# A change to a kernel

A Trainium2 kernel in Tile for eight cores. Each change is traced through the code before it is run; then its result is given, and at the end why.

## The reference

~~~python
import math
import jax, jax.numpy as jnp
from jax import lax
import numpy as np
D_MODEL = 1024
BATCH = 1
SEQ = 1024
DEPTH = 1
DEC_BATCH = 1
DEC_SEQ = 4096
PAST_LEN = 128
HEAD_DIM = 64
N_HEADS = 8
KV_HEADS = 2
GROUP = N_HEADS // KV_HEADS
D_ATTN = N_HEADS * HEAD_DIM
D_KV = KV_HEADS * HEAD_DIM
D_CONV = D_MODEL // 2
CONV_GROUPS = 8
D_MIX = D_ATTN + D_CONV
WINDOW = 128
BLOCK = 128
KEY_SPAN = BLOCK + 2 * WINDOW
CONV_K = 31
CONV_PAD = (CONV_K - 1) // 2
PROJ_WIDTH = D_ATTN + 2 * D_KV + D_ATTN + 2 * D_CONV + D_CONV
SPLITS = (D_ATTN, D_ATTN + D_KV, D_ATTN + 2 * D_KV, 2 * D_ATTN + 2 * D_KV,
          2 * D_ATTN + 2 * D_KV + 2 * D_CONV)
EPS = 1e-6
NEG = -1e30
kernel_name = "hymba_swa_conformer_encoder"
def rms_norm(x, g):
    xf = x.astype(jnp.float32)
    y = xf * lax.rsqrt(jnp.mean(xf * xf, axis=-1, keepdims=True) + EPS)
    return (y * g.astype(jnp.float32)).astype(x.dtype)
def layer_norm(x, g, b):
    xf = x.astype(jnp.float32)
    mu = jnp.mean(xf, axis=-1, keepdims=True)
    var = jnp.mean(jnp.square(xf - mu), axis=-1, keepdims=True)
    y = (xf - mu) * lax.rsqrt(var + EPS)
    return (y * g.astype(jnp.float32) + b.astype(jnp.float32)).astype(x.dtype)
def alibi_slopes(n):
    return jnp.asarray([2.0 ** (-8.0 * (h + 1) / n) for h in range(n)], dtype=jnp.float32)
def windowed_gqa(q, k, v, sink):
    B, L, H, Dh = q.shape
    nblk = L // BLOCK
    qb = q.reshape(B, nblk, BLOCK, KV_HEADS, GROUP, Dh)
    kp = jnp.pad(k, ((0, 0), (WINDOW, WINDOW), (0, 0), (0, 0)))
    vp = jnp.pad(v, ((0, 0), (WINDOW, WINDOW), (0, 0), (0, 0)))
    scale = 1.0 / math.sqrt(Dh)
    slopes = alibi_slopes(N_HEADS).reshape(KV_HEADS, GROUP)[:, :, None, None]
    sk = sink.astype(jnp.float32).reshape(KV_HEADS, GROUP)[:, :, None, None]
    qi_idx = jnp.arange(BLOCK)[:, None]
    kj_idx = jnp.arange(KEY_SPAN)[None, :]
    dist = qi_idx - kj_idx + WINDOW
    adist = jnp.abs(dist)
    bias = -slopes * adist.astype(jnp.float32)
    def one_block(i):
        qi = lax.dynamic_index_in_dim(qb, i, axis=1, keepdims=False)
        ki = lax.dynamic_slice_in_dim(kp, i * BLOCK, KEY_SPAN, axis=1)
        vi = lax.dynamic_slice_in_dim(vp, i * BLOCK, KEY_SPAN, axis=1)
        s = jnp.einsum('bqkgd,bskd->bkgqs', qi, ki,
                       preferred_element_type=jnp.float32) * scale + bias
        key_pos = i * BLOCK - WINDOW + kj_idx
        valid = (adist <= WINDOW) & (key_pos >= 0) & (key_pos < L)
        s = jnp.where(valid, s, NEG)
        m = jnp.maximum(jnp.max(s, axis=-1, keepdims=True), sk)
        p = jnp.exp(s - m)
        denom = jnp.sum(p, axis=-1, keepdims=True) + jnp.exp(sk - m)
        w = (p / denom).astype(v.dtype)
        return jnp.einsum('bkgqs,bskd->bqkgd', w, vi)
    out = lax.map(one_block, jnp.arange(nblk))
    return jnp.transpose(out, (1, 0, 2, 3, 4, 5)).reshape(B, L, H * Dh)
def conformer_conv(u, dw_w, dw_b, ln_g, ln_b):
    val, gate = jnp.split(u, 2, axis=-1)
    h = val * jax.nn.sigmoid(gate)
    h = lax.conv_general_dilated(h, dw_w[:, None, :], window_strides=(1,),
                                 padding=[(CONV_PAD, CONV_PAD)],
                                 dimension_numbers=('NWC', 'WIO', 'NWC'),
                                 feature_group_count=D_CONV) + dw_b
    h = layer_norm(h, ln_g, ln_b)
    return jax.nn.silu(h)
def hybrid_layer(x, norm_g, w_in, sink, dw_w, dw_b, ln_g, ln_b, w_out):
    B, L, _ = x.shape
    h = rms_norm(x, norm_g)
    proj = h @ w_in
    q, k, v, g_attn, u_conv, g_conv = jnp.split(proj, SPLITS, axis=-1)
    q = q.reshape(B, L, N_HEADS, HEAD_DIM)
    k = k.reshape(B, L, KV_HEADS, HEAD_DIM)
    v = v.reshape(B, L, KV_HEADS, HEAD_DIM)
    attn = windowed_gqa(q, k, v, sink)
    conv = conformer_conv(u_conv, dw_w, dw_b, ln_g, ln_b)
    mix = jnp.concatenate([attn * jax.nn.silu(g_attn),
                           conv * jax.nn.silu(g_conv)], axis=-1)
    return x + mix @ w_out
def trunk(x, norm_g, w_in, attn_sink, dw_w, dw_b, conv_ln_g, conv_ln_b, w_out, final_g):
    for l in range(DEPTH):
        x = hybrid_layer(x, norm_g[l], w_in[l], attn_sink[l], dw_w[l], dw_b[l],
                         conv_ln_g[l], conv_ln_b[l], w_out[l])
    return rms_norm(x, final_g)
def setup_float32(seed: int = 0) -> dict:
    key = jax.random.key(0)
    ks = jax.random.split(key, 12)
    f32 = jnp.float32
    x_prompt = jax.random.normal(ks[0], (BATCH, SEQ, D_MODEL), f32)
    x_sample = jax.random.normal(ks[1], (DEC_BATCH, DEC_SEQ, D_MODEL), f32)
    norm_g = 1.0 + 0.02 * jax.random.normal(ks[2], (DEPTH, D_MODEL), f32)
    w_in = jax.random.normal(ks[3], (DEPTH, D_MODEL, PROJ_WIDTH), f32) * D_MODEL ** -0.5
    attn_sink = 0.5 * jax.random.normal(ks[4], (DEPTH, N_HEADS), f32)
    dw_w = jax.random.normal(ks[5], (DEPTH, CONV_K, D_CONV), f32) * CONV_K ** -0.5
    dw_b = 0.02 * jax.random.normal(ks[6], (DEPTH, D_CONV), f32)
    conv_ln_g = 1.0 + 0.02 * jax.random.normal(ks[7], (DEPTH, D_CONV), f32)
    conv_ln_b = 0.02 * jax.random.normal(ks[8], (DEPTH, D_CONV), f32)
    w_out = jax.random.normal(ks[9], (DEPTH, D_MIX, D_MODEL), f32) * D_MIX ** -0.5
    final_g = 1.0 + 0.02 * jax.random.normal(ks[10], (D_MODEL,), f32)
    return {"x_prompt": x_prompt, "x_sample": x_sample, "norm_g": norm_g, "w_in": w_in,
            "attn_sink": attn_sink, "dw_w": dw_w, "dw_b": dw_b, "conv_ln_g": conv_ln_g,
            "conv_ln_b": conv_ln_b, "w_out": w_out, "final_g": final_g}
def reference_float32(x_prompt, x_sample, norm_g, w_in, attn_sink, dw_w, dw_b, conv_ln_g, conv_ln_b,
              w_out, final_g):
    y_prompt = trunk(x_prompt, norm_g, w_in, attn_sink, dw_w, dw_b, conv_ln_g, conv_ln_b,
                     w_out, final_g)
    y_sample = trunk(x_sample, norm_g, w_in, attn_sink, dw_w, dw_b, conv_ln_g, conv_ln_b,
                     w_out, final_g)
    return (y_prompt, y_sample)
_drawn_inputs = setup_float32
def setup_float32(seed=0):
    import zlib
    import numpy as np
    out = dict(_drawn_inputs(seed))
    spreads = {}
    factors = {'norm_g': 6.787,
     'attn_sink': 8.0,
     'dw_b': 18.662,
     'conv_ln_g': 34.932,
     'conv_ln_b': 35.617,
     'final_g': 8.497}
    for name, (base, spread) in spreads.items():
        noise = np.random.default_rng([zlib.crc32(name.encode()), seed]).standard_normal(out[name].shape)
        drawn = base * np.exp(spread * noise) if base else spread * noise
        out[name] = __import__('jax').numpy.asarray(drawn.astype(out[name].dtype))
    for name, factor in factors.items():
        out[name] = (out[name] * factor).astype(out[name].dtype)
    return out
def setup_inputs():
    return {k: jnp.asarray(v).astype(jnp.bfloat16) for k, v in setup_float32(0).items()}
def reference(**inputs):
    out = reference_float32(**{k: v.astype(jnp.float32) for k, v in inputs.items()})
    return jax.tree.map(lambda v: v.astype(jnp.bfloat16), out)
~~~

## The kernel

This version passes the check below.

~~~python
import numpy as np
from concourse import bass, mybir
from concourse.libnrt import PhysicalAddress
from concourse.replica_groups import get_dma_mask_from_physical, logical_to_physical_core_id
BF = mybir.dt.bfloat16
F32 = mybir.dt.float32
ACT = mybir.ActivationFunctionType
ALU = mybir.AluOpType
D = 1024
NB = 5
T = NB * 128
EPS = 1e-6
SEG = (0, 544)
PADT = 704
GROUPS = [list(range(8))]
def input_shard_spec():
    ax = ("core_a", "core_b", "hbm")
    return {"x_prompt": (None, ax, None), "x_sample": (None, ax, None)}
def _tables():
    q = np.arange(128)[:, None]
    j = np.arange(384)[None, :]
    dist = np.abs(q - j + 128)
    far = np.where(dist <= 128, dist, 1e33).astype(np.float32)
    stack = (np.arange(128)[:, None] % 32 == np.arange(32)[None, :]).astype(np.float32)
    ident = np.eye(128, dtype=np.float32)
    edge = np.zeros((8, 2), np.float32)
    edge[0, 0] = 1e33
    edge[7, 1] = 1e33
    return ident, far, stack, edge
def kernel(tc, ins, outs):
    nc = tc.nc
    V, G, A, PE, SP = nc.vector, nc.gpsimd, nc.scalar, nc.tensor, nc.sync
    ident_np, far_np, stack_np, edge_np = _tables()
    ident_d = nc.inline_tensor(ident_np, "k_ident")
    far_d = nc.inline_tensor(far_np, "k_far")
    stack_d = nc.inline_tensor(stack_np, "k_stack")
    edge_d = nc.inline_tensor(edge_np, "k_edge")
    w_in = ins["w_in"][0]
    w_out_d = ins["w_out"][0]
    pid = nc.partition_id()
    from contextlib import ExitStack
    from itertools import chain, repeat
    with ExitStack() as top:
        a = top.enter_context(tc.sbuf_pool(name="a", bufs=1))
        ov = top.enter_context(tc.sbuf_pool(name="ov", bufs=1))
        wk = top.enter_context(tc.sbuf_pool(name="wk", bufs=2))
        psum = top.enter_context(tc.psum_pool(name="ps", bufs=2))
        top.enter_context(tc.manual_schedule(engines={nc.gpsimd.engine}))
        x = a.tile([128, NB, D], BF, name="x")
        mixT = a.tile([128, 8, T], BF, name="mixT")
        w_out = a.tile([128, 8, D], BF, name="w_out")
        fg = a.tile([128, D], BF, name="fg")
        ident = a.tile([128, 128], BF, name="ident")
        mhalf = a.tile([128, 8], F32, name="mhalf")
        gate = a.tile([128, 8, T], BF, name="gate")
        qT = a.tile([128, 4, T], BF, name="qT")
        kv = a.tile([128, 2, 9, 128], BF, name="kv")
        def over(shape, dt, name, offset):
            return ov.tile(shape, dt, name=name, offset=offset)
        h2 = over([128, 4, PADT], BF, "h2", 97792)
        hT = over([128, 8, T], BF, "hT", 75264)
        identf = over([128, 128], F32, "identf", 74752)
        kvr = over([128, 10, 768], BF, "kvr", 54272)
        her = over([128, 10, 256], BF, "her", 16384)
        dw = over([32, 512], BF, "dw", 72704)
        V.memset(dw[:], 0.0)
        A.dma_start(out=identf[:], in_=ident_d[:, :])
        ng = a.tile([128, 8], BF, name="ng")
        G.dma_start(out=ng[:], in_=ins["norm_g"][0].rearrange("(k p) -> p k", p=128))
        for tb in range(4):
            SP.dma_start(out=x[:, tb, :], in_=ins["x_sample"][0, tb * 128:(tb + 1) * 128, :])
        SP.dma_start(out=x[:, 4, :], in_=ins["x_prompt"][0])
        w = {}
        offs = {"kv": (512, 256, 16384), "u": (1280, 1024, 0), "ga": (768, 512, 37888), "q": (0, 512, 21504),
                "gc": (2304, 512, 46080)}
        for name, (c0, n, off) in offs.items():
            w[name] = over([128, 8, n], BF, "w_" + name, off)
        pieces = [("q", 0, 512, 4), ("u", 512, 512, 2), ("u", 0, 512, 2), ("ga", 0, 512, 4),
                  ("gc", 0, 512, 8)]
        SP.dma_start(out=w["kv"][:], in_=w_in[:, 512:768].rearrange("(k p) n -> p k n", p=128))
        far = over([128, 384], F32, "far", 69632)
        SP.dma_start(out=far[:], in_=far_d[:, :])
        SP.dma_start(out=dw[0:31, :], in_=ins["dw_w"][0])
        prm = a.tile([128, 3, 4], BF, name="prm")
        for i, nm in enumerate(("dw_b", "conv_ln_g", "conv_ln_b")):
            SP.dma_start(out=prm[:, i, :], in_=ins[nm][0].rearrange("(b p) -> p b", p=128))
        sinkb = a.tile([128, 8], BF, name="sinkb")
        SP.dma_start(out=sinkb[:], in_=ins["attn_sink"][0:1, :].broadcast_to([128, 8]))
        stackf = a.tile([128, 32], F32, name="stackf")
        SP.dma_start(out=stackf[:], in_=stack_d[:, :])
        for name, h, m, kk in pieces:
            c0 = offs[name][0]
            for k in range(0, 8, kk):
                SP.dma_start(out=w[name][:, k:k + kk, h:h + m],
                             in_=w_in[k * 128:(k + kk) * 128, c0 + h:c0 + h + m].rearrange("(k p) n -> p k n", p=128))
        SP.dma_start(out=w_out[:], in_=w_out_d.rearrange("(k p) n -> p k n", p=128))
        V.memset(mhalf[:], -0.5)
        for s in (0, 9):
            V.memset(kvr[:, s, :], 0.0)
        V.memset(h2[:, :, 542:544], 0.0)
        V.memset(h2[:, :, 702:704], 0.0)
        he = a.tile([128, 4, 4, 16], BF, name="he")
        V.memset(he[:], 0.0)
        onesm = a.tile([128, 128], BF, name="onesm")
        V.memset(onesm[:], 1.0 / 512)
        ones1 = a.tile([128, 128], BF, name="ones1")
        V.memset(ones1[:], 1.0)
        V.tensor_copy(ident[:], identf[:])
        ngf = a.tile([128, 8], F32, name="ngf")
        V.tensor_copy(ngf[:], ng[:])
        ss = a.tile([128, NB], F32, name="ss")
        rr = a.tile([128, NB], F32, name="rr")
        kp = psum.tile([128, 512], F32, name="kp", tag="s", bufs=3)
        vp = psum.tile([128, 512], F32, name="vp", tag="s", bufs=3)
        kvp = psum.tile([128, 2, 128], F32, name="kvp", tag="s", bufs=3)
        xn, tp = {}, {}
        def square(tb):
            junk = wk.tile([128, D], BF, name="junk", tag="t1")
            A.activation(junk[:], x[:, tb, :], ACT.Square, scale=1.0 / 32, accum_out=ss[:, tb:tb + 1])
            G.tensor_scalar(ss[:, tb:tb + 1], ss[:, tb:tb + 1], EPS, 0.0, ALU.add, ALU.add)
            G.tensor_tensor(rr[:, tb:tb + 1], ss[:, tb:tb + 1], mhalf[:, 0:1], ALU.pow)
        def normed(tb):
            xn[tb] = wk.tile([128, D], BF, name="xn", tag="t2")
            V.tensor_scalar(xn[tb][:], x[:, tb, :], rr[:, tb:tb + 1], None, ALU.mult)
            tp[tb] = psum.tile([128, 8, 128], BF, name="tp", tag="t")
            for k in range(8):
                PE.transpose(tp[tb][:, k, :], xn[tb][:, k * 128:(k + 1) * 128], ident[:])
        def moved(tb):
            tok = slice(tb * 128, (tb + 1) * 128)
            V.tensor_tensor(hT[:, :, tok], tp[tb][:], ngf[:].unsqueeze(2).broadcast_to([128, 8, 128]), ALU.mult)
        def keys(tb):
            tok = slice(tb * 128, (tb + 1) * 128)
            ko = kp[:, tok] if tb < 4 else kvp[:, 0, :]
            vo = vp[:, tok] if tb < 4 else kvp[:, 1, :]
            for k in range(8):
                PE.matmul(ko, w["kv"][:, k, 0:128], hT[:, k, tok], start=k == 0, stop=k == 7)
            for k in range(8):
                PE.matmul(vo, hT[:, k, tok], w["kv"][:, k, 128:256], start=k == 0, stop=k == 7)
        dve_order = ExitStack()
        dve_order.enter_context(tc.manual_schedule(engines={nc.vector.engine}))
        with tc.manual_schedule(engines={nc.tensor.engine}):
            for tb in range(NB):
                square(tb)
            normed(0)
            normed(1)
            for tb in range(NB):
                moved(tb)
                if tb + 2 < NB:
                    normed(tb + 2)
                keys(tb)
        wq2 = over([128, 8, 4, 2, 64], BF, "wq2", 29696)
        for g in range(2):
            V.tensor_copy(wq2[:, :, :, g, :], w["q"][:, :, g * 256:(g + 1) * 256].rearrange("p k (i n) -> p k i n", i=4))
        A.copy(kv[:, 0, 1:5, :].rearrange("p b t -> p (b t)"), kp[:])
        A.copy(kv[:, 1, 1:5, :].rearrange("p b t -> p (b t)"), vp[:])
        A.copy(kv[:, :, 7, :], kvp[:])
        kve = a.tile([128, 2, 3, 128], BF, name="kve")
        for e, s in enumerate((7, 4, 1)):
            V.tensor_copy(kve[:, :, e, :], kv[:, :, s, :])
        edge = a.tile([128, 2], F32, name="edge")
        G.dma_start(out=edge[:], in_=edge_d[bass.ds(pid, 1), :].broadcast_to([128, 2]))
        G.dma_start(out=fg[:], in_=ins["final_g"][None, :].broadcast_to([128, D]))
        bias = [over([128, 8, 384], BF, "bias0", 85504), over([128, 8, 384], BF, "bias1", 91648),
                a.tile([128, 8, 384], BF, name="bias2"), a.tile([128, 8, 384], BF, name="bias3")]
        def build_bias(v):
            fv = far
            if v:
                fv = over([128, 384], F32, "farv%d" % v, 71168)
                G.tensor_copy(fv[:], far[:])
                if v & 1:
                    G.tensor_scalar(fv[:, 0:128], far[:, 0:128], edge[:, 0:1], 0.0, ALU.add, ALU.add)
                if v & 2:
                    G.tensor_scalar(fv[:, 256:384], far[:, 256:384], edge[:, 1:2], 0.0, ALU.add, ALU.add)
            for h in range(8):
                G.tensor_scalar(bias[v][:, h, :], fv[:], -(2.0 ** -(h + 1)), 0.0, ALU.mult, ALU.add)
        build_bias(0)
        with tc.collective(replica_groups=GROUPS, shared_outs=[kvr[:]], sems=1) as cc:
            inc = cc.remote_dma_broadcast_einops(kvr[:, 1:9, :], kve[:].rearrange("p a b c -> p (a b c)"),
                                                 remote_sem=cc.sems[0], repeat="R p f -> S p R f")
            cc.wait_inc(cc.sems[0], inc, acquire=[kvr[:]])
        prmf = a.tile([128, 3, 4], F32, name="prmf")
        hprm = a.tile([128, 3, 4], F32, name="hprm")
        sink = a.tile([128, 8], F32, name="sink")
        nsink = a.tile([128, 8], F32, name="nsink")
        stack = a.tile([128, 32], BF, name="stack")
        wst = a.tile([128, 16, 8], BF, name="wst")
        wc = a.tile([128, 128, 32], BF, name="wc")
        def params():
            V.tensor_copy(prmf[:], prm[:])
            V.tensor_scalar(hprm[:], prm[:], 0.5, None, ALU.mult)
            V.tensor_copy(sink[:], sinkb[:])
            V.tensor_scalar(nsink[:], sinkb[:], -1.0, None, ALU.mult)
            V.tensor_copy(stack[:], stackf[:])
            dwT = over([32, 16, 32], BF, "dwT", 73728)
            V.transpose(dwT[:].rearrange("p a b -> p (a b)"), dw[:])
            for j in range(4):
                V.tensor_scalar(wst[32 * j:32 * j + 32, :, :], dwT[:, :, j::4], 0.5, None, ALU.mult)
        def build_wc():
            G.tensor_tensor(wc[:], stack[:].unsqueeze(1).broadcast_to([128, 128, 32]),
                            wst[:].rearrange("p a k -> p (a k)").unsqueeze(2).broadcast_to([128, 128, 32]), ALU.mult)
        def banks(tags):
            while True:
                yield from tags
        def proj(wt, c0, big, small, late=False):
            for k in range(8):
                lhsT = wt[:, k, c0:c0 + 128]
                PE.matmul(big, lhsT, hT[:, k, 0:512], start=k == 0, stop=k == 7)
                if not late:
                    PE.matmul(small, lhsT, hT[:, k, 512:640], start=k == 0, stop=k == 7)
                yield
            if late:
                for k in range(8):
                    PE.matmul(small, wt[:, k, c0:c0 + 128], hT[:, k, 512:640], start=k == 0, stop=k == 7)
                yield
        BUFS = {"m": 2, "p": 1, "s": 3, "t": 2}
        def bank(tag):
            return psum.tile([128, 512], F32, name="bk_" + tag, tag=tag, bufs=BUFS[tag])
        def gates(nm, tags):
            pp = bank("p")
            o = 0 if nm == "ga" else 4
            for i in range(4):
                pb = bank(next(tags))
                yield from proj(w[nm], i * 128, pb[:], pp[:, i * 128:(i + 1) * 128], i == 0)
                tg = wk.tile([128, 512], BF, name="tg")
                A.activation(tg[:], pb[:], ACT.Tanh, scale=0.5)
                V.scalar_tensor_tensor(gate[:, o + i, 0:512], tg[:], 1.0, pb[:], ALU.add, ALU.mult)
            tg = wk.tile([128, 512], BF, name="tg")
            A.activation(tg[:], pp[:], ACT.Tanh, scale=0.5)
            V.scalar_tensor_tensor(gate[:, o:o + 4, 512:640], tg[:].rearrange("p (i t) -> p i t", i=4), 1.0,
                                   pp[:].rearrange("p (i t) -> p i t", i=4), ALU.add, ALU.mult)
        def drain(gen):
            for _ in gen:
                pass
        params()
        dve_order.close()
        def queries():
            qp = bank("p")
            for i in range(4):
                qb = bank("m")
                yield from proj(wq2[:].rearrange("p k i g n -> p k (i g n)"), i * 128, qb[:], qp[:, i * 128:(i + 1) * 128])
                A.mul(qT[:, i, 0:512], qb[:], 0.125)
            A.mul(qT[:, :, 512:640], qp[:].rearrange("p (i t) -> p i t", i=4), 0.125)
        bias_of = (bias[1], bias[0], bias[0], bias[2], bias[3])
        def attention(tb, fill, gated=True):
            bt = bias_of[tb]
            fill = iter(fill) if isinstance(fill, tuple) else repeat(fill)
            s0 = tb if tb < 4 else 6
            tok = slice(tb * 128, (tb + 1) * 128)
            nm_ = wk.tile([128, 8], F32, name="nm_")
            sm = wk.tile([128, 8], F32, name="sm")
            av = wk.tile([128, 8, 64], F32, name="av", bufs=1)
            def scores(i):
                ps = []
                for g in range(2):
                    sp_ = psum.tile([128, 384], F32, name="sp_", tag="s", bufs=3)
                    PE.matmul(sp_[:], qT[64 * g:64 * g + 64, i, tok],
                              kv[64 * g:64 * g + 64, 0, s0:s0 + 3, :].rearrange("p a t -> p (a t)"),
                              start=True, stop=True)
                    ps.append(sp_)
                out = []
                for g in range(2):
                    h = 4 * g + i
                    V.tensor_tensor_reduce(ps[g][:], ps[g][:], bt[:, h, :], -1.0, nsink[:, h:h + 1],
                                           ALU.add, ALU.min, nm_[:, h:h + 1])
                    p = wk.tile([128, 384], BF, name="p", bufs=4)
                    A.activation(p[:], ps[g][:], ACT.Exp, bias=nm_[:, h:h + 1], scale=-1.0, accum_out=sm[:, h:h + 1])
                    out.append(p)
                return out
            nxt = scores(0)
            yield next(fill)
            for i in range(4):
                cur = nxt
                if i < 3:
                    nxt = scores(i + 1)
                yield next(fill)
                ptv = psum.tile([128, 512], F32, name="ptv", tag="t", bufs=2)
                pt = ptv[:].bitcast(BF)
                for g in range(2):
                    for kb in range(3):
                        c = (g * 3 + kb) * 128
                        PE.transpose(pt[:, c:c + 128], cur[g][:, kb * 128:(kb + 1) * 128], ident[:])
                pts = wk.tile([128, 2, 3, 128], BF, name="pts")
                (V.tensor_copy if i % 2 else A.copy)(pts[:].rearrange("p g k t -> p (g k t)"), pt[:, 0:768])
                yield next(fill)
                if i == 3:
                    es = wk.tile([128, 8], F32, name="es")
                    V.tensor_tensor(es[:], nm_[:], sink[:], ALU.add)
                    A.activation(es[:], es[:], ACT.Exp)
                    den = wk.tile([128, 8], F32, name="den")
                    V.tensor_tensor(den[:], es[:], sm[:], ALU.add)
                    V.tensor_scalar(den[:], den[:], 0.5, None, ALU.mult)
                    rd = wk.tile([128, 8], F32, name="rd")
                    V.reciprocal(rd[:], den[:])
                for g in range(2):
                    for kb in range(3):
                        PE.matmul(ptv[:, 384 + 64 * g:448 + 64 * g], pts[:, g, kb, :],
                                  kv[:, 1, s0 + kb, 64 * g:64 * g + 64], start=kb == 0, stop=kb == 2)
                A.copy(av[:, i::4, :], ptv[:, 384:512].rearrange("p (g d) -> p g d", g=2))
            ao = wk.tile([128, 8, 64], BF, name="ao")
            V.tensor_tensor(ao[:], av[:], rd[:].unsqueeze(2).broadcast_to([128, 8, 64]), ALU.mult)
            yield 2 * next(fill)
            aoT = psum.tile([128, 4, 128], BF, name="aoT", tag="t", bufs=2)
            for i in range(4):
                PE.transpose(aoT[:, i, :], ao[:].rearrange("p h d -> p (h d)")[:, i * 128:(i + 1) * 128], ident[:])
            if gated:
                V.tensor_tensor(mixT[:, 0:4, tok], aoT[:], gate[:, 0:4, tok], ALU.mult)
            else:
                V.tensor_copy(mixT[:, 0:4, tok], aoT[:])
        hc = over([128, 4, T], BF, "hc", 97792)
        def conv_mm(pb, b, k, src):
            for q in range(4):
                PE.matmul(pb(slice(32 * q, 32 * q + 32)), wc[:, (4 * b + q) * 8 + k, :], src(st[:, b, q, :], 4 * k),
                          start=k == 0, stop=k == 7, tile_position=(0, 32 * q))
        def conv_a():
            for h in range(2):
                pb = bank("m")
                for b in (2 * h, 2 * h + 1):
                    o = b % 2 * 256
                    for k in range(8):
                        conv_mm(lambda r: pb[r, o:o + 256], b, k, lambda s_, c: s_[:, 128 + c:384 + c])
                        yield
                for b in (2 * h, 2 * h + 1):
                    o = b % 2 * 256
                    A.activation(hc[:, b, 0:256], pb[:, o:o + 256], ACT.Identity, bias=prmf[:, 0, b:b + 1])
        def conv_b():
            for b in range(4):
                pb = bank("m")
                for k in range(8):
                    conv_mm(lambda r: pb[r, 0:256].rearrange("p (a t) -> p a t", a=2), b, k,
                            lambda s_, c: s_[:, c:c + 512].rearrange("p (a t) -> p a t", a=4)[:, 0::3, :])
                    yield
                for k in range(8):
                    conv_mm(lambda r: pb[r, 256:384], b, k, lambda s_, c: s_[:, 544 + c:672 + c])
                    if k % 4 == 3:
                        yield
                A.activation(hc[:, b, 256:640], pb[:, 0:384], ACT.Identity, bias=prmf[:, 0, b:b + 1])
        rbs = a.tile([128, T], BF, name="rbs")
        def conv_norm(c0, c1, waits):
            n = c1 - c0
            for _ in range(waits[0]):
                yield
            pn = bank("p")
            for b in range(4):
                PE.matmul(pn[:, 0:n], onesm[:], hc[:, b, c0:c1], start=b == 0, stop=b == 3)
            sq = over([128, 4, n], BF, "sq%d" % c0, 81920)
            for b in range(4):
                V.tensor_tensor(hc[:, b, c0:c1], hc[:, b, c0:c1], pn[:, 0:n], ALU.subtract)
                (A.activation(sq[:, b, :], hc[:, b, c0:c1], ACT.Square) if b % 2 == 0 else
                 G.tensor_tensor(sq[:, b, :], hc[:, b, c0:c1], hc[:, b, c0:c1], ALU.mult))
            for _ in range(waits[1]):
                yield
            nb = n // 128
            for t in range(nb):
                for b in range(4):
                    PE.matmul(pn[:, n + t:n + t + 1], sq[:, b, t * 128:(t + 1) * 128], onesm[:, 0:1],
                              start=b == 0, stop=b == 3)
            ve = wk.tile([128, 8], F32, name="ve")
            V.tensor_scalar(ve[:, 0:nb], pn[:, n:n + nb], EPS, None, ALU.add)
            rs = wk.tile([128, 8], F32, name="rs")
            G.tensor_tensor(rs[:, 0:nb], ve[:, 0:nb], mhalf[:, 0:nb], ALU.pow)
            dg = wk.tile([128, 3, 128], BF, name="dg")
            for t in range(nb):
                V.tensor_scalar(dg[:, t, :], ident[:], rs[:, t:t + 1], None, ALU.mult)
            for _ in range(waits[2]):
                yield
            PE.matmul(pn[:, 0:n], ones1[:], dg[:, 0:nb, :].rearrange("p a t -> p (a t)"), start=True, stop=True)
            A.copy(rbs[:, c0:c1], pn[:, 0:n])
        def conv_out(h0, t0, n):
            z0 = wk.tile([128, 4, n], BF, name="z0", tag="t1")
            tz = wk.tile([128, 4, n], BF, name="tz", tag="t2")
            V.tensor_tensor(z0[:], hc[:, :, h0:h0 + n], rbs[:, h0:h0 + n].unsqueeze(1).broadcast_to([128, 4, n]), ALU.mult)
            for b in range(4):
                A.activation(tz[:, b, :], z0[:, b, :], ACT.Tanh, scale=hprm[:, 1, b:b + 1], bias=hprm[:, 2, b:b + 1])
                V.tensor_scalar(z0[:, b, :], z0[:, b, :], prmf[:, 1, b:b + 1], prmf[:, 2, b:b + 1], ALU.mult, ALU.add)
            for b in (0, 2):
                (G if b else V).tensor_tensor(z0[:, b:b + 2, :], z0[:, b:b + 2, :], gate[:, 4 + b:6 + b, t0:t0 + n], ALU.mult)
                V.scalar_tensor_tensor(mixT[:, 4 + b:6 + b, t0:t0 + n], tz[:, b:b + 2, :], 1.0, z0[:, b:b + 2, :],
                                       ALU.add, ALU.mult)
        ev = {1: (0, "e1"), 2: (16384, "e2"), 0: (32768, "e0"), 3: (49152, "e3"), 4: (65536, "e4")}
        cnt = [0]
        P2P = (1, 2, 0, 3, 4)
        def norm_b():
            yield from conv_norm(256, 640, (3, 11, 9))
            conv_out(256, 0, 128)
            conv_out(384, 384, 256)
        def along(g, h):
            for _ in g:
                next(h, None)
                yield 1
            drain(h)
        last = ExitStack()
        slots = {}
        def open_last():
            for tb in P2P:
                slots[tb] = over([128, 8, D], BF, ev[tb][1], ev[tb][0])
            slots["cc"] = last.enter_context(tc.collective(replica_groups=GROUPS,
                                                           shared_outs=[slots[tb][:] for tb in P2P], sems=2 * len(P2P)))
        def send(tb, o):
            every, cc = slots[tb], slots["cc"]
            for arm in tc.SwitchCoreId([mybir.EngineType.Pool], n=128):
                rank = arm.logical % 8
                root = arm.logical - rank
                dst = [logical_to_physical_core_id(root + r, arm.node_id_4) for r in range(8)]
                to = PhysicalAddress.from_phys(dst[0], node_id=arm.node_id_4)
                masks = [get_dma_mask_from_physical(d, dst[0]) for d in dst]
                if rank == 0:
                    cc.wait_entry_barrier(synchronizes=[every[:]])
                for sem, rows in parts(tb):
                    if rank:
                        cc.remote_dma(every[rows, rank, :], o[rows, :], remote_sem=cc.sems[sem], pid=to.pnc,
                                      routing_id=to.rid, dma_engine_mask=masks[rank])
                    else:
                        cc.wait_inc(cc.sems[sem], sum(m.bit_count() for m in masks[1:]), acquire=[every[rows]])
            return every
        def parts(tb):
            n = 2 * P2P.index(tb)
            return [(n, slice(0, 64)), (n + 1, slice(64, 128))]
        def output(tb, tg="m"):
            n_ = cnt[0] % 2
            cnt[0] += 1
            y = over([128, D], F32, "y%d" % tb, 85504 + 4096 * n_)
            o = over([128, D], BF, "o%d" % tb, 93696 + 2048 * n_)
            s2 = wk.tile([128, 4], F32, name="s2")
            ps = [bank(tg), bank(tg)]
            for k0 in (0, 4):
                for n in range(2):
                    for k in range(k0, k0 + 4):
                        PE.matmul(ps[n][:], mixT[:, k, tb * 128:(tb + 1) * 128], w_out[:, k, n * 512:(n + 1) * 512],
                                  start=k == 0, stop=k == 7)
                        yield
            for n in range(2):
                half = slice(n * 512, (n + 1) * 512)
                V.scalar_tensor_tensor(y[:, half], ps[n][:], 0.25, x[:, tb, half], ALU.mult, ALU.add)
                junk = wk.tile([128, 512], BF, name="junk2")
                A.activation(junk[:], y[:, half], ACT.Square, scale=1.0 / 32, accum_out=s2[:, n:n + 1])
            G.tensor_scalar(s2[:, 2:3], s2[:, 0:1], s2[:, 1:2], EPS, ALU.add, ALU.add)
            G.tensor_tensor(s2[:, 3:4], s2[:, 2:3], mhalf[:, 0:1], ALU.pow)
            V.scalar_tensor_tensor(o[:, 0:512], y[:, 0:512], s2[:, 3:4], fg[:, 0:512], ALU.mult, ALU.mult)
            A.activation(o[:, 512:1024], y[:, 512:1024], ACT.Copy, scale=s2[:, 3:4])
            V.tensor_tensor(o[:, 512:1024], o[:, 512:1024], fg[:, 512:1024], ALU.mult)
            every = send(tb, o)
            if tb < 4:
                dst = outs[1][0].rearrange("(r b p) f -> b p r f", r=8, b=4)[tb]
            else:
                dst = outs[0][0].rearrange("(r p) f -> p r f", r=8)
            SP.dma_start(out=dst[:, 0, :], in_=o[:], cond=pid == 0)
            for _, rows in parts(tb):
                SP.dma_start(out=dst[rows, 1:8, :], in_=every[rows, 1:8, :], cond=pid == 0)
        def mix(main, filler):
            for n in main:
                for _ in range(n):
                    next(filler, None)
        def seq(*gens):
            for g in gens:
                for _ in g:
                    yield 1
        for s in (0, 9):
            V.memset(her[:, s, :], 0.0)
        def conv_in():
            for b in range(4):
                if b % 2 == 0:
                    pp = bank("p")
                    pv = pp[:].rearrange("p (b e t) -> p b e t", b=2, e=2)
                gb, vb = bank("m"), bank("m")
                yield from proj(w["u"], 512 + b * 128, gb[:], pv[:, b % 2, 0, :], b % 2 == 0)
                tg = wk.tile([128, 512], BF, name="tg")
                A.activation(tg[:], gb[:], ACT.Tanh, scale=0.5)
                yield from proj(w["u"], b * 128, vb[:], pv[:, b % 2, 1, :])
                V.scalar_tensor_tensor(h2[:, b, 15:527], tg[:], 1.0, vb[:], ALU.add, ALU.mult)
                if b % 2:
                    tg = wk.tile([128, 512], BF, name="tg")
                    tp_ = tg[:, 0:256].rearrange("p (b t) -> p b t", b=2)
                    A.activation(tp_, pv[:, :, 0, :], ACT.Tanh, scale=0.5)
                    V.scalar_tensor_tensor(h2[:, b - 1:b + 1, 559:687], tp_, 1.0, pv[:, :, 1, :], ALU.add, ALU.mult)
            for e, o in enumerate((559, 15, 687 - 15, 527 - 15)):
                V.tensor_copy(he[:, :, e, 0:15], h2[:, :, o:o + 15])
        top.enter_context(tc.manual_schedule(engines={nc.tensor.engine}))
        f = chain(queries(), conv_in())
        for _ in range(9):
            next(f)
        mix(attention(1, (8, 4, 4, 4, 4, 3, 3, 3, 3, 3), False), f)
        coll = ExitStack()
        cc = coll.enter_context(tc.collective(replica_groups=GROUPS, shared_outs=[her[:]], sems=1))
        build_bias(1)
        kvr6 = kvr[:].rearrange("p s (a e t) -> p s a e t", a=2, e=3)
        G.tensor_copy(kv[:, :, 0, :], kvr6[:, bass.ds(pid, 1), :, 1, :].squeeze(1))
        G.tensor_copy(kv[:, :, 6, :], kvr6[:, bass.ds(pid, 1), :, 0, :].squeeze(1))
        G.tensor_copy(kv[:, :, 5, :], kvr6[:, bass.ds(pid + 2, 1), :, 2, :].squeeze(1))
        G.tensor_copy(kv[:, :, 8, :], kvr6[:, bass.ds(pid + 2, 1), :, 0, :].squeeze(1))
        build_bias(3)
        mix(chain(attention(2, 3, False), attention(0, 3, False)), f)
        drain(f)
        build_wc()
        inc = cc.remote_dma_broadcast_einops(her[:, 1:9, :], he[:].rearrange("p a b c -> p (a b c)"),
                                             remote_sem=cc.sems[0], repeat="R p f -> S p R f")
        cc.wait_inc(cc.sems[0], inc, acquire=[her[:]])
        coll.close()
        her6 = her[:].rearrange("p s (b e t) -> p s b e t", b=4, e=4)
        G.tensor_copy(h2[:, :, 544:559], her6[:, bass.ds(pid, 1), :, 2, 0:15].squeeze(1))
        G.tensor_copy(h2[:, :, 0:15], her6[:, bass.ds(pid, 1), :, 3, 0:15].squeeze(1))
        G.tensor_copy(h2[:, :, 687:702], her6[:, bass.ds(pid + 2, 1), :, 0, 0:15].squeeze(1))
        G.tensor_copy(h2[:, :, 527:542], her6[:, bass.ds(pid + 2, 1), :, 1, 0:15].squeeze(1))
        st = over([128, 4, 4, PADT], BF, "st", 0)
        for q in range(4):
            for j in range(4):
                (SP if j % 2 else G).dma_start(out=st[32 * j:32 * j + 32, :, q, 0:PADT - 3],
                              in_=h2[32 * q:32 * q + 32, :, j:j + PADT - 3])
        build_bias(2)
        f = gates("ga", banks(("m",)))
        mix(attention(4, 3, False), f)
        drain(f)
        for tok in (slice(0, 384), slice(512, 640)):
            G.tensor_tensor(mixT[:, 0:4, tok], mixT[:, 0:4, tok], gate[:, 0:4, tok], ALU.mult)
        f = gates("gc", banks(("m",)))
        mix(attention(3, 3), f)
        drain(f)
        drain(conv_a())
        drain(along(conv_b(), conv_norm(0, 256, (3, 10, 7))))
        conv_out(0, 128, 256)
        open_last()
        drain(along(seq(output(1), output(2, "s")), norm_b()))
        for g in (output(0), output(3, "s"), output(4)):
            drain(g)
        last.close()
~~~

## The check

Each version is built for the chip and then run in the instruction-level simulator with its race detector on. The run must end, and the outputs must be finite and agree with the reference within bounds. A version can fail by a data race, a semaphore race, a deadlock, NaN or inf, wrong values, a read of memory that it has not written, or a refusal by the build. The simulator fills memory that was never written with NaN and refuses most reads of bytes that still belong to an earlier tile. Tile gives a tile its slot at its first write; tiles of one tag take their slots in the order in which the code first writes them, while other ready work may be reordered; a deadlock over slots is found when the kernel is built. The race detector takes semaphore waits and drains, with what follows from them, as order. Queue order serves between TensorE's matmuls and transposes, except in the row-tile case below; on another engine it does not order a compute instruction's write after an earlier compute instruction's read, whatever the distance. It also counts as data races, when nothing orders them, two engines on one PSUM bank and 32-partition quadrant, reads included; two matmuls from different row tiles of one tiling mode into one bank and quadrant; and two Pool instructions in which different Q7 cores both read or both write the same 16 partitions, the cores being counted from each operand's start partition. A wait on an engine's compute instruction covers its earlier compute instructions. Most reads of SBUF or PSUM bytes last written under another tensor's name are refused, padding included.

## Change 1, to the kernel above

~~~diff
--- before.py
+++ after.py
@@ -106,6 +106,8 @@
         ones1 = a.tile([128, 128], BF, name="ones1")
         V.memset(ones1[:], 1.0)
         V.tensor_copy(ident[:], identf[:])
+        ident4 = a.tile([128, 128], BF, name="ident4")
+        V.tensor_scalar(ident4[:], identf[:], 4.0, None, ALU.mult)
         ngf = a.tile([128, 8], F32, name="ngf")
         V.tensor_copy(ngf[:], ng[:])
         ss = a.tile([128, NB], F32, name="ss")
@@ -240,8 +242,9 @@
                 yield from proj(wq2[:].rearrange("p k i g n -> p k (i g n)"), i * 128, qb[:], qp[:, i * 128:(i + 1) * 128])
                 A.mul(qT[:, i, 0:512], qb[:], 0.125)
             A.mul(qT[:, :, 512:640], qp[:].rearrange("p (i t) -> p i t", i=4), 0.125)
+        done, ungated = set(), []
         bias_of = (bias[1], bias[0], bias[0], bias[2], bias[3])
-        def attention(tb, fill, gated=True):
+        def attention(tb, fill):
             bt = bias_of[tb]
             fill = iter(fill) if isinstance(fill, tuple) else repeat(fill)
             s0 = tb if tb < 4 else 6
@@ -302,10 +305,11 @@
             aoT = psum.tile([128, 4, 128], BF, name="aoT", tag="t", bufs=2)
             for i in range(4):
                 PE.transpose(aoT[:, i, :], ao[:].rearrange("p h d -> p (h d)")[:, i * 128:(i + 1) * 128], ident[:])
-            if gated:
+            if "ga" in done:
                 V.tensor_tensor(mixT[:, 0:4, tok], aoT[:], gate[:, 0:4, tok], ALU.mult)
             else:
                 V.tensor_copy(mixT[:, 0:4, tok], aoT[:])
+                ungated.append(tok)
         hc = over([128, 4, T], BF, "hc", 97792)
         def conv_mm(pb, b, k, src):
             for q in range(4):
@@ -381,6 +385,7 @@
         P2P = (1, 2, 0, 3, 4)
         def norm_b():
             yield from conv_norm(256, 640, (3, 11, 9))
+        def out_b():
             conv_out(256, 0, 128)
             conv_out(384, 384, 256)
         def along(g, h):
@@ -416,27 +421,27 @@
             n = 2 * P2P.index(tb)
             return [(n, slice(0, 64)), (n + 1, slice(64, 128))]
         def output(tb, tg="m"):
-            n_ = cnt[0] % 2
+            n_ = cnt[0]
             cnt[0] += 1
-            y = over([128, D], F32, "y%d" % tb, 85504 + 4096 * n_)
-            o = over([128, D], BF, "o%d" % tb, 93696 + 2048 * n_)
+            o = over([128, D], BF, "o%d" % tb, 85504 + 2048 * n_)
             s2 = wk.tile([128, 4], F32, name="s2")
             ps = [bank(tg), bank(tg)]
+            for n in range(2):
+                PE.matmul(ps[n][:], ident4[:], x[:, tb, n * 512:(n + 1) * 512], start=True, stop=False)
+                yield
             for k0 in (0, 4):
                 for n in range(2):
                     for k in range(k0, k0 + 4):
                         PE.matmul(ps[n][:], mixT[:, k, tb * 128:(tb + 1) * 128], w_out[:, k, n * 512:(n + 1) * 512],
-                                  start=k == 0, stop=k == 7)
+                                  start=False, stop=k == 7)
                         yield
             for n in range(2):
-                half = slice(n * 512, (n + 1) * 512)
-                V.scalar_tensor_tensor(y[:, half], ps[n][:], 0.25, x[:, tb, half], ALU.mult, ALU.add)
                 junk = wk.tile([128, 512], BF, name="junk2")
-                A.activation(junk[:], y[:, half], ACT.Square, scale=1.0 / 32, accum_out=s2[:, n:n + 1])
-            G.tensor_scalar(s2[:, 2:3], s2[:, 0:1], s2[:, 1:2], EPS, ALU.add, ALU.add)
+                A.activation(junk[:], ps[n][:], ACT.Square, scale=1.0 / 32, accum_out=s2[:, n:n + 1])
+            G.tensor_scalar(s2[:, 2:3], s2[:, 0:1], s2[:, 1:2], 16 * EPS, ALU.add, ALU.add)
             G.tensor_tensor(s2[:, 3:4], s2[:, 2:3], mhalf[:, 0:1], ALU.pow)
-            V.scalar_tensor_tensor(o[:, 0:512], y[:, 0:512], s2[:, 3:4], fg[:, 0:512], ALU.mult, ALU.mult)
-            A.activation(o[:, 512:1024], y[:, 512:1024], ACT.Copy, scale=s2[:, 3:4])
+            V.scalar_tensor_tensor(o[:, 0:512], ps[0][:], s2[:, 3:4], fg[:, 0:512], ALU.mult, ALU.mult)
+            A.activation(o[:, 512:1024], ps[1][:], ACT.Copy, scale=s2[:, 3:4])
             V.tensor_tensor(o[:, 512:1024], o[:, 512:1024], fg[:, 512:1024], ALU.mult)
             every = send(tb, o)
             if tb < 4:
@@ -475,10 +480,6 @@
             for e, o in enumerate((559, 15, 687 - 15, 527 - 15)):
                 V.tensor_copy(he[:, :, e, 0:15], h2[:, :, o:o + 15])
         top.enter_context(tc.manual_schedule(engines={nc.tensor.engine}))
-        f = chain(queries(), conv_in())
-        for _ in range(9):
-            next(f)
-        mix(attention(1, (8, 4, 4, 4, 4, 3, 3, 3, 3, 3), False), f)
         coll = ExitStack()
         cc = coll.enter_context(tc.collective(replica_groups=GROUPS, shared_outs=[her[:]], sems=1))
         build_bias(1)
@@ -488,37 +489,43 @@
         G.tensor_copy(kv[:, :, 5, :], kvr6[:, bass.ds(pid + 2, 1), :, 2, :].squeeze(1))
         G.tensor_copy(kv[:, :, 8, :], kvr6[:, bass.ds(pid + 2, 1), :, 0, :].squeeze(1))
         build_bias(3)
-        mix(chain(attention(2, 3, False), attention(0, 3, False)), f)
+        build_bias(2)
+        build_wc()
+        st = over([128, 4, 4, PADT], BF, "st", 0)
+        def exchange():
+            inc = cc.remote_dma_broadcast_einops(her[:, 1:9, :], he[:].rearrange("p a b c -> p (a b c)"),
+                                                 remote_sem=cc.sems[0], repeat="R p f -> S p R f")
+            cc.wait_inc(cc.sems[0], inc, acquire=[her[:]])
+            coll.close()
+            her6 = her[:].rearrange("p s (b e t) -> p s b e t", b=4, e=4)
+            G.tensor_copy(h2[:, :, 544:559], her6[:, bass.ds(pid, 1), :, 2, 0:15].squeeze(1))
+            G.tensor_copy(h2[:, :, 0:15], her6[:, bass.ds(pid, 1), :, 3, 0:15].squeeze(1))
+            G.tensor_copy(h2[:, :, 687:702], her6[:, bass.ds(pid + 2, 1), :, 0, 0:15].squeeze(1))
+            G.tensor_copy(h2[:, :, 527:542], her6[:, bass.ds(pid + 2, 1), :, 1, 0:15].squeeze(1))
+            for q in range(4):
+                for j in range(4):
+                    (SP if j % 2 else G).dma_start(out=st[32 * j:32 * j + 32, :, q, 0:PADT - 3],
+                                                   in_=h2[32 * q:32 * q + 32, :, j:j + PADT - 3])
+        def stream():
+            yield from queries()
+            yield from conv_in()
+            exchange()
+            yield from gates("ga", banks(("m",)))
+            done.add("ga")
+            for tok in ungated:
+                G.tensor_tensor(mixT[:, 0:4, tok], mixT[:, 0:4, tok], gate[:, 0:4, tok], ALU.mult)
+            yield from gates("gc", banks(("m",)))
+            yield from conv_a()
+            yield from along(conv_b(), conv_norm(0, 256, (3, 10, 7)))
+        f = stream()
+        for _ in range(9):
+            next(f)
+        mix(chain(attention(1, (8, 4, 4, 4, 4, 3, 3, 3, 3, 3)), *(attention(tb, n) for tb, n in ((2, 4), (0, 4), (4, 4), (3, 5)))), f)
         drain(f)
-        build_wc()
-        inc = cc.remote_dma_broadcast_einops(her[:, 1:9, :], he[:].rearrange("p a b c -> p (a b c)"),
-                                             remote_sem=cc.sems[0], repeat="R p f -> S p R f")
-        cc.wait_inc(cc.sems[0], inc, acquire=[her[:]])
-        coll.close()
-        her6 = her[:].rearrange("p s (b e t) -> p s b e t", b=4, e=4)
-        G.tensor_copy(h2[:, :, 544:559], her6[:, bass.ds(pid, 1), :, 2, 0:15].squeeze(1))
-        G.tensor_copy(h2[:, :, 0:15], her6[:, bass.ds(pid, 1), :, 3, 0:15].squeeze(1))
-        G.tensor_copy(h2[:, :, 687:702], her6[:, bass.ds(pid + 2, 1), :, 0, 0:15].squeeze(1))
-        G.tensor_copy(h2[:, :, 527:542], her6[:, bass.ds(pid + 2, 1), :, 1, 0:15].squeeze(1))
-        st = over([128, 4, 4, PADT], BF, "st", 0)
-        for q in range(4):
-            for j in range(4):
-                (SP if j % 2 else G).dma_start(out=st[32 * j:32 * j + 32, :, q, 0:PADT - 3],
-                              in_=h2[32 * q:32 * q + 32, :, j:j + PADT - 3])
-        build_bias(2)
-        f = gates("ga", banks(("m",)))
-        mix(attention(4, 3, False), f)
-        drain(f)
-        for tok in (slice(0, 384), slice(512, 640)):
-            G.tensor_tensor(mixT[:, 0:4, tok], mixT[:, 0:4, tok], gate[:, 0:4, tok], ALU.mult)
-        f = gates("gc", banks(("m",)))
-        mix(attention(3, 3), f)
-        drain(f)
-        drain(conv_a())
-        drain(along(conv_b(), conv_norm(0, 256, (3, 10, 7))))
         conv_out(0, 128, 256)
         open_last()
         drain(along(seq(output(1), output(2, "s")), norm_b()))
-        for g in (output(0), output(3, "s"), output(4)):
+        out_b()
+        for g in (output(0, "t"), output(3), output(4, "s")):
             drain(g)
         last.close()
~~~

### Trace

1. Hunks in order.
   - `ident4`: a new 256 B tile in pool `a`, written by VectorE from `identf`.
   - `done`, `ungated`: the Python `gated` argument becomes a test made at trace time.
   - `norm_b` is split, so its two `conv_out` calls move to `out_b`.
   - `output`: `y` goes; `o` gets five offsets `85504 + 2048 * n_`; x enters PSUM through `ident4`; EPS is scaled by 16; the reads are now of `ps`.
   - The her collective opens before attention(1). `build_bias(2)`, `build_wc()` and the `st` tile object move up.
   - `exchange`, `gates`, `conv_a`, `conv_b` and `conv_norm` join one `stream`, mixed with all five attentions.
   - The tail uses bank tags "t", "m", "s" for outputs 0, 3, 4.

2. Space. Is there room for 256 B more?
   - Pool `a`, padded to 32 B: three 10240 tiles, 16384, 2048, 5120, 4608, 1536, 12288 (bias2, bias3), 8192 (wc) and 1280, plus the small ones, give 84352. With `ident4` that is 84608.
   - `ov` ends with h2 at 97792 + 5632 = 103424.
   - `wk`: t1 and t2 4096 each, tg 2048, av 2048, p 3072, pts 3072, ao 2048, dg 1536, junk2 2048, and 512 of small tiles make 24576.
   - The sum is 212608. The Trainium skill's SBUF page gives about 208 KiB usable, about 212,800, so about 200 B are left. It fits, narrowly; any reserve of the builder's own is not printed.

3. `ident4` values. `V.tensor_scalar(ident4[:], identf[:], 4.0, None, ALU.mult)` reads `identf` after its DMA, as the `ident` copy beside it does. It writes all 128 columns, and the first reader is `output`.

4. Arithmetic of `output`. The old form was y = 0.25·ps + x. The new ps is 4x + mix@w_out = 4y. Square with scale 1/32 sums to 16·mean(y²); adding `16 * EPS` and raising to −0.5 gives rsqrt/4. Then ps·rsqrt/4·fg = y·rsqrt·fg, the same result. Each bank's first matmul has `start=True` and the sixteen later ones `start=False`, with one group per bank, so the has_written rule of the PSUM page is kept. `x` and `ident4` are both bf16, N is 512, and output is one fp32 bank.

5. PSUM readers. ScalarE squares ps[0] and ps[1]; VectorE then reads ps[0] and ScalarE ps[1]. VectorE's read needs s2[:,3:4], which follows both Squares through Pool, so no two engines meet in ps[0].

6. `o` slots. Call order 1, 2, 0, 3, 4 gives 85504, 87552, 89600, 91648, 93696, ending at 95744. These lie over bias0 (85504–91648) and bias1 (91648–97792), last read by attentions 2 and 0, traced long before. sq256 ends at 81920 + 3072 = 84992, below. No `o` is reused while its remote DMA is reading.

7. Stream count.
   - `queries` yields 32; `conv_in` 17+16+17+16 = 66, to 98; ga 33, to 131; gc 33, to 164; conv_a 32, to 196; conv_b 40, to 236.
   - Consumption: 9 first, then attention(1) 42 to 51, attention(2) 9·4+8 = 44 to 95, attention(0) to 139, attention(4) to 183, attention(3) 55 to 238.

8. Is qT written before `scores`? Next 9 passes the eight yields of i=0, so its `A.mul` is traced. scores(1) comes after next 17, scores(2) after 25, scores(3) after 33; each qT row is traced by then, and the 512:640 part at 33.

9. Gating. `done.add("ga")` happens at next 132, inside attention(0)'s last fill (132–139). `ungated` then holds the tokens of attentions 1 and 2, 128:384, and Pool multiplies them once. Attention(0) tests `"ga" in done` after that fill and gates directly, as do 4 and 3. The 512:640 gates are written before `gates` returns. Every block is gated exactly once.

10. `exchange` at next 99. `cc` in the closure is the her collective, since that assignment is the later one. `he` is written at the end of `conv_in`. The her edge rows 0 and 9 are memset before the collective opens. `st` (0–22528) covers w_u, her and the start of w_q; its first write is the DMAs after the her6 copies, and w_u's last matmul is traced earlier. Creating the object early claims nothing, because a slot is given at first write.

11. hc lies over h2. Its first write is in `conv_a` (next 165 on), after the sixteen st DMAs of `exchange`, h2's last readers. sq0 at 81920 lies over hT's end (85504); hT's last readers are gc's matmuls, traced before `conv_a`. Both orders hold. Conv reads st up to column 700, inside the written 701.

12. Does the in-order Pool queue deadlock with the in-order TensorE queue? Pool runs bias1, kv copies, bias3, bias2, wc, then the her exchange. That exchange needs `conv_in`, whose matmuls sit in the TensorE queue after pieces of attentions 1, 2 and 0; these need bias0, bias1 and kv rows, all earlier on Pool. TensorE's conv waits on st, so on her from all cores, which needs their `conv_in`. No cycle appears.

13. Early build steps. bias2 writes `farv2` over `farv3` on the same engine, with the slot released after its readers; `far` is not yet overwritten, as e4 comes at the end. `wst` and `stack` come from `params()`, so wc's sources exist.

14. Banks: "p" goes qp, conv_in's two, ga, gc, pn in code order; "m" is used by the stream alone until `output`; "s" and "t" by attention alone. Each tag's first writes follow code order on TensorE. In the tail, outputs 0, 3, 4 take t, m, s, whose earlier users are all read by then.

15. Tail on Pool. Output(1) now yields 18. norm_b does its sq at next 4 and its `pow` at 15, both before send(1); its last matmul is at 24, during output(2). `out_b` runs after both sends and before outputs 0, 3, 4, which read its mixT tokens 0:128 and 384:640. Outputs 1 and 2 need 128:384, given by `conv_out(0, 128, 256)`. Rank 0's waits in `send` depend only on the cores' ready signals for the last collective and on other ranks' sends, so `out_b`'s Pool product is late but not blocked for ever. Semaphore numbers and counts in `send` are unaltered.

16. Weighing. Values, gating, overlays and queue orders all close. What remains is the narrow margin of step 2 and a slot cycle among the unprinted scheduler choices on ScalarE and VectorE. The riskiest new access is the st write in `exchange`, closed by its place after the her6 copies and `conv_in`. A pass is forecast.

Verdict before the run: it passes the check (chance of passing: 80 in 100).

### Result

The version passed the check.

## Why change 1 passed

A near version gave wrong values:

~~~text
AssertionError: relative error 2.999860e+00 > 2e-2
assert 2.999859677385326 < 0.02
~~~

From that version to this one:

~~~diff
--- before.py
+++ after.py
@@ -386,4 +386,5 @@
         def norm_b():
             yield from conv_norm(256, 640, (3, 11, 9))
+        def out_b():
             conv_out(256, 0, 128)
             conv_out(384, 384, 256)
@@ -437,6 +438,6 @@
             for n in range(2):
                 junk = wk.tile([128, 512], BF, name="junk2")
-                A.activation(junk[:], ps[n][:], ACT.Square, scale=0.25 / 32, accum_out=s2[:, n:n + 1])
-            G.tensor_scalar(s2[:, 2:3], s2[:, 0:1], s2[:, 1:2], EPS, ALU.add, ALU.add)
+                A.activation(junk[:], ps[n][:], ACT.Square, scale=1.0 / 32, accum_out=s2[:, n:n + 1])
+            G.tensor_scalar(s2[:, 2:3], s2[:, 0:1], s2[:, 1:2], 16 * EPS, ALU.add, ALU.add)
             G.tensor_tensor(s2[:, 3:4], s2[:, 2:3], mhalf[:, 0:1], ALU.pow)
             V.scalar_tensor_tensor(o[:, 0:512], ps[0][:], s2[:, 3:4], fg[:, 0:512], ALU.mult, ALU.mult)
@@ -515,14 +516,15 @@
                 G.tensor_tensor(mixT[:, 0:4, tok], mixT[:, 0:4, tok], gate[:, 0:4, tok], ALU.mult)
             yield from gates("gc", banks(("m",)))
+            yield from conv_a()
+            yield from along(conv_b(), conv_norm(0, 256, (3, 10, 7)))
         f = stream()
         for _ in range(9):
             next(f)
-        mix(chain(attention(1, (8, 4, 4, 4, 4, 3, 3, 3, 3, 3)), *(attention(tb, 3) for tb in (2, 0, 4, 3))), f)
+        mix(chain(attention(1, (8, 4, 4, 4, 4, 3, 3, 3, 3, 3)), *(attention(tb, n) for tb, n in ((2, 4), (0, 4), (4, 4), (3, 5)))), f)
         drain(f)
-        drain(conv_a())
-        drain(along(conv_b(), conv_norm(0, 256, (3, 10, 7))))
         conv_out(0, 128, 256)
         open_last()
         drain(along(seq(output(1), output(2, "s")), norm_b()))
+        out_b()
         for g in (output(0, "t"), output(3), output(4, "s")):
             drain(g)
~~~

In the new `output` the residual enters PSUM through `ident4`, four times the identity, so `ps` holds 4x + mix@w_out = 4y. The old 0.25 factor that brought this back to y is gone, so the normalisation must cancel it.

`scale=1.0 / 32` squares 4y/32, and the sum over 1024 columns is 16·mean(y²). `16 * EPS` keeps the ratio, and the power of −0.5 gives a quarter of rsqrt(mean(y²) + EPS). That quarter cancels the 4 in `V.scalar_tensor_tensor(o[:, 0:512], ps[0][:], s2[:, 3:4], ...)` and in the ScalarE copy of `ps[1]`. This is arithmetic from the code, set against the reference's `rms_norm`.

The near version wrote `scale=0.25 / 32` with plain `EPS`. Its statistic was mean(y²) + EPS, but the lines that make `o` still read the unscaled `ps`. Every output was four times too large, a relative error of 3; the message prints 2.999860e+00.

The accumulation is also sound: each bank gets one `start=True` matmul, then `start=False`, as the Trainium skill's PSUM page asks. The regrouped stream keeps gating single, because `done.add("ga")` is traced inside the last fill of attention(0), after `ungated` has taken blocks 1 and 2.

On a chip. No chip run of this version is shown, and a pass in the simulator leaves that open.

The trace in hindsight. Step 4 decided it, with the arithmetic the near run confirms. The space sum of step 2 and the pull counts of step 7 recount correctly.

Step 4: "the sixteen later ones" for each bank is eight; sixteen is both banks together.

Step 14: `"s" and "t" by attention alone` is false: `kp`, `vp` and `kvp` use "s" earlier, `tp` uses "t", and `output(2, "s")` also uses "s".

Step 15: "late but not blocked for ever" is laid to rank 0's waits; `cc.wait_inc` by default executes nothing and holds no engine.

The pass settles both open doubts: the narrow margin, and a slot cycle on ScalarE or VectorE.

To carry over. When a scaled term is accumulated in PSUM before a norm, carry the factor through the square's scale, EPS and the final multiply, and check that it cancels in every line that writes the output.
